# Rebalancing of the opening and the conv layernorm: vector loads on the ACT queue, four transpose banks, squares summed on GpSimd, more last-block taps on the PE, weight splits moved

A Trainium2 kernel in raw Bass, reviewed for correctness before it was run.

## The reference

~~~python
import jax, jax.numpy as jnp
from jax import lax
import numpy as np
D_MODEL = 1024
BATCH = 1
SEQ = 512
DEPTH = 2
CHUNK = 64
N_MIXERS = 2
N_HEADS = 16
HEAD_DIM = D_MODEL // N_HEADS
D_FF = 4 * D_MODEL
CONV_WIDTH = 31
Q_BLOCK = 128
RMS_EPS = 1e-6
LN_EPS = 1e-5
MASK_VALUE = -1e30
N_CONV_LAYERS = (DEPTH + 1) // 2
N_ATTN_LAYERS = DEPTH // 2
kernel_name = "hybrid_conformer_conv_fox_sqrelu_sandwich"
def rmsnorm(x, g):
    xf = x.astype(jnp.float32)
    y = xf * lax.rsqrt(jnp.mean(jnp.square(xf), axis=-1, keepdims=True) + RMS_EPS)
    return (y * g.astype(jnp.float32)).astype(x.dtype)
def layernorm(x, g, b):
    xf = x.astype(jnp.float32)
    mu = jnp.mean(xf, axis=-1, keepdims=True)
    var = jnp.mean(jnp.square(xf - mu), axis=-1, keepdims=True)
    y = (xf - mu) * lax.rsqrt(var + LN_EPS)
    return (y * g.astype(jnp.float32) + b.astype(jnp.float32)).astype(x.dtype)
def conformer_conv(h, pw1_w, pw1_b, dw_w, dw_b, ln_g, ln_b, pw2_w, pw2_b):
    a = h @ pw1_w + pw1_b
    u, gate = jnp.split(a, 2, axis=-1)
    u = u * jax.nn.sigmoid(gate)
    y = lax.conv_general_dilated(
        u, dw_w[:, None, :],
        window_strides=(1,),
        padding=((CONV_WIDTH - 1, 0),),
        dimension_numbers=("NWC", "WIO", "NWC"),
        feature_group_count=D_MODEL) + dw_b
    y = layernorm(y, ln_g, ln_b)
    y = jax.nn.silu(y)
    return y @ pw2_w + pw2_b
def forgetting_attention(h, w_in, b_f, w_o):
    B, S, _ = h.shape
    proj = h @ w_in
    q = proj[..., :D_MODEL]
    k = proj[..., D_MODEL:2 * D_MODEL]
    v = proj[..., 2 * D_MODEL:3 * D_MODEL]
    f_logit = proj[..., 3 * D_MODEL:].astype(jnp.float32) + b_f.astype(jnp.float32)
    log_f = jax.nn.log_sigmoid(f_logit)
    F = jnp.cumsum(log_f, axis=1).transpose(0, 2, 1)
    def heads(t):
        return t.reshape(B, S, N_HEADS, HEAD_DIM).transpose(0, 2, 1, 3)
    q, k, v = heads(q), heads(k), heads(v)
    n_blocks = S // Q_BLOCK
    qb = q.reshape(B, N_HEADS, n_blocks, Q_BLOCK, HEAD_DIM).transpose(2, 0, 1, 3, 4)
    Fq = F.reshape(B, N_HEADS, n_blocks, Q_BLOCK).transpose(2, 0, 1, 3)
    kpos = jnp.arange(S)
    scale = HEAD_DIM ** -0.5
    def attend(args):
        q_blk, f_blk, blk = args
        qpos = blk * Q_BLOCK + jnp.arange(Q_BLOCK)
        s = jnp.einsum("bhqd,bhkd->bhqk", q_blk, k,
                       preferred_element_type=jnp.float32) * scale
        s = s + (f_blk[..., None] - F[:, :, None, :])
        s = jnp.where(kpos[None, :] <= qpos[:, None], s, MASK_VALUE)
        p = jax.nn.softmax(s, axis=-1)
        return jnp.einsum("bhqk,bhkd->bhqd", p.astype(v.dtype), v)
    o = lax.map(attend, (qb, Fq, jnp.arange(n_blocks)))
    o = o.transpose(1, 0, 3, 2, 4).reshape(B, S, D_MODEL)
    return o @ w_o
def sqrelu_mlp(h, w_up, w_down):
    return jnp.square(jax.nn.relu(h @ w_up)) @ w_down
def setup_inputs(seed: int = 0) -> dict:
    key = jax.random.key(seed)
    ks = jax.random.split(key, 20)
    f32 = jnp.float32
    D, H = D_MODEL, N_HEADS
    nrm = lambda k, shape, s: jax.random.normal(k, shape, f32) * s
    return {
        "x": jax.random.normal(ks[0], (BATCH, SEQ, D), f32),
        "g_mix_pre": 1.0 + nrm(ks[1], (DEPTH, D), 0.02),
        "g_mix_post": 1.0 + nrm(ks[2], (DEPTH, D), 0.02),
        "g_ffn_pre": 1.0 + nrm(ks[3], (DEPTH, D), 0.02),
        "g_ffn_post": 1.0 + nrm(ks[4], (DEPTH, D), 0.02),
        "conv_pw1_w": nrm(ks[5], (N_CONV_LAYERS, D, 2 * D), D ** -0.5),
        "conv_pw1_b": nrm(ks[6], (N_CONV_LAYERS, 2 * D), 0.02),
        "conv_dw_w": nrm(ks[7], (N_CONV_LAYERS, CONV_WIDTH, D), CONV_WIDTH ** -0.5),
        "conv_dw_b": nrm(ks[8], (N_CONV_LAYERS, D), 0.02),
        "conv_ln_g": 1.0 + nrm(ks[9], (N_CONV_LAYERS, D), 0.02),
        "conv_ln_b": nrm(ks[10], (N_CONV_LAYERS, D), 0.02),
        "conv_pw2_w": nrm(ks[11], (N_CONV_LAYERS, D, D), D ** -0.5),
        "conv_pw2_b": nrm(ks[12], (N_CONV_LAYERS, D), 0.02),
        "attn_w_in": nrm(ks[13], (N_ATTN_LAYERS, D, 3 * D + H), D ** -0.5),
        "attn_b_f": 1.0 + nrm(ks[14], (N_ATTN_LAYERS, H), 0.5),
        "attn_w_o": nrm(ks[15], (N_ATTN_LAYERS, D, D), D ** -0.5),
        "mlp_w_up": nrm(ks[16], (DEPTH, D, D_FF), D ** -0.5),
        "mlp_w_down": nrm(ks[17], (DEPTH, D_FF, D), D_FF ** -0.5),
    }
def reference(x, g_mix_pre, g_mix_post, g_ffn_pre, g_ffn_post,
              conv_pw1_w, conv_pw1_b, conv_dw_w, conv_dw_b, conv_ln_g, conv_ln_b,
              conv_pw2_w, conv_pw2_b, attn_w_in, attn_b_f, attn_w_o,
              mlp_w_up, mlp_w_down):
    for i in range(DEPTH):
        j = i // N_MIXERS
        h = rmsnorm(x, g_mix_pre[i])
        if i % N_MIXERS == 0:
            m = conformer_conv(h, conv_pw1_w[j], conv_pw1_b[j], conv_dw_w[j], conv_dw_b[j],
                               conv_ln_g[j], conv_ln_b[j], conv_pw2_w[j], conv_pw2_b[j])
        else:
            m = forgetting_attention(h, attn_w_in[j], attn_b_f[j], attn_w_o[j])
        x = x + rmsnorm(m, g_mix_post[i])
        h = rmsnorm(x, g_ffn_pre[i])
        x = x + rmsnorm(sqrelu_mlp(h, mlp_w_up[i], mlp_w_down[i]), g_ffn_post[i])
    return x
_drawn_inputs = setup_inputs
def setup_inputs(seed=0):
    import zlib
    import numpy as np
    out = dict(_drawn_inputs(seed))
    spreads = {}
    factors = {'g_mix_post': 2.866,
     'g_ffn_pre': 3.336,
     'g_ffn_post': 10.733,
     'conv_pw1_b': 3.153,
     'conv_ln_g': 2.83,
     'conv_ln_b': 3.283,
     'conv_pw2_b': 4.759}
    for name, (base, spread) in spreads.items():
        noise = np.random.default_rng([zlib.crc32(name.encode()), seed]).standard_normal(out[name].shape)
        drawn = base * np.exp(spread * noise) if base else spread * noise
        out[name] = __import__('jax').numpy.asarray(drawn.astype(out[name].dtype))
    for name, factor in factors.items():
        out[name] = (out[name] * factor).astype(out[name].dtype)
    return out
~~~

## The kernel before

This version passed the check below.

Parts that the change does not touch are left out, as marked.

~~~python
import concourse.bass as bass
from concourse import mybir
F32 = mybir.dt.float32
F32R = mybir.dt.float32r
ALU = mybir.AluOpType
ACT = mybir.ActivationFunctionType
ds = bass.ds
P = 128
D = 1024
S = 512
KB = D // P
TB = S // P
FF = 4 * D
HEADS = 16
HD = D // HEADS
PAIRS = HEADS // 2
W = 31
PADW = S + W + 1
PE_TAPS = 12
DVE_TAPS = W - PE_TAPS
MORE_TAPS = 4
WARM_SQ, WARM_ROOT, WARM_NORM, WARM_TAPS, WARM_SUB = 4, 5, 13, 4, 10
MASK = 1e30
RMS_EPS = 1e-6
LN_EPS = 1e-5
N_PW1 = 0
N_PW2 = N_PW1 + 4
N_MLP0 = N_PW2 + 2
N_ATT = N_MLP0 + 16
N_WO = N_ATT + PAIRS
N_MLP1 = N_WO + 2
STEPS = N_MLP1 + 16
V_MIX_PRE, V_MIX_POST, V_FFN_PRE, V_FFN_POST = 0, 2, 4, 6
V_PW1B, V_DWB, V_LNG, V_LNB, V_PW2B, V_DW = 8, 10, 11, 12, 13, 14
V_ROWS = V_DW + W
ST_PRE = ("pre0", "pre1", "pre2", "pre3")
ST_POST = ("post0", "post1", "post2", "post3")
ST_VAR = "var"
NTH = {name: n + 1 for n, name in enumerate(
    ["pre0", "var", "post0", "pre1", "post1", "pre2", "post2", "pre3", "post3"])}
RINV_NTH = {name: n + 1 for n, name in enumerate(["pre0", "pre1", "pre2", "pre3"])}
SEQ = [("P", 0), ("P", 1), ("S", 0), ("S", 1), ("V", 0), ("P", 2), ("S", 2), ("S", 3), ("P", 3),
# ... lines 43 to 46 left out
PARTS_OF_P = 12
def build(nc, x, g_mix_pre, g_mix_post, g_ffn_pre, g_ffn_post, conv_pw1_w, conv_pw1_b, conv_dw_w,
# ... lines 49 to 52 left out
    nc.alloc_sbuf_tensor("slab", [P, (nc.sbuf_usable_end - nc.sbuf_base - 256) // 4], F32)
    def put(name, shape, dt, where=None):
        n = 4
        for s in shape[1:]:
# ... lines 57 to 114 left out
    FZ, FB, FABS, FEXP, FLN, FLOG, FCUM, FONE = range(8)
# ... lines 116 to 133 left out
    psum = nc.alloc_psum_tensor("psum", [P, 8, 512], F32)
    STAT, SCORE, TRP, OUTP = 6, 4, (6, 3), 7
    sem_names = (
        "x_loaded0 x_loaded1 x_loaded2 x_loaded3 vec_loaded wf_loaded raw0 raw1 consts zeroed "
        "vt_done vec_ready xt_done xt_copied "
        "w_hi0 w_hi1 w_ready0 w_ready1 unit0 unit1 "
        "h_hi h_ready p_sq p_sum stat root irms_done spread bcast rinv_done "
        "m_done m_sq m_sum m_zero t1_done x_done "
        "glu_t glu_g glu_s glu_u u_hi u_ready dw_hi dw_lo diag conv_done tap_act tap acc y_done y_sum "
        "mean c_sub c_sq c_sum c_nrm c_silu c_hi c_ready "
        "up_evac up_sq up_hi a_ready dn_evac "
        "wf_zero wf_hi wf_ready f_done f_z f_b f_abs f_exp f_ln f_log f_cum f_hi f_lo f_one f_rows f_base f_ready sel "
        "pr_evac q_hi q_ready k_hi k_ready vtr v_hi v_ready "
        "sc_done sc_seen sc_evac ex_done rc_done p_ready t_done p_hi pt_ready pv_done o_hi o_ready "
        "out_tr out_copied stored"
    ).split()
    s = {n: nc.alloc_semaphore(n) for n in sem_names}
    raw = (s["raw0"], s["raw1"])
    w_hi = (s["w_hi0"], s["w_hi1"])
    w_ready = (s["w_ready0"], s["w_ready1"])
    unit = (s["unit0"], s["unit1"])
    def flat(ap):
        return ap.rearrange("p a b -> p (a b)")
    def vcol(row, k):
        if isinstance(k, int):
            return vec[:, k, row:row + 1]
# ... lines 160 to 169 left out
    with nc.Block() as block:
        @block.sync
        def _(sp):
            def load(n, r, parts):
                if not (isinstance(n, int) and n == 0):
                    sp.wait_ge(w_ready[r], 2 * n)
                for dst, src in parts:
                    sp.dma_start(dst, src).then_inc(raw[r], 16)
            def by_rows(w, r, col):
                wr = w.rearrange("(k p) f -> p k f", p=P)
                c = col if isinstance(col, int) else None
                sl = slice(c, c + 2 * P) if c is not None else ds(col, 2 * P)
                return [(wraw[:, r, 4 * k:4 * k + 4, :], wr[:, 4 * k:4 * k + 4, sl]) for k in range(2)]
            def by_cols(w, r, cols):
                wr = w.rearrange("(k p) f -> p k f", p=P)
                return [(wraw[:, r, :, P * c:P * c + P], wr[:, :, ds(cols[c], P)]) for c in range(2)]
            xr = x[0].rearrange("(q p) d -> p q d", p=P)
            for c in range(4):
                cols = slice(c * 2 * P, (c + 1) * 2 * P)
                sp.dma_start(xin[:, :, cols], xr[:, :, cols]).then_inc(s[f"x_loaded{c}"], 16)
            rows = [(V_MIX_PRE, 2, g_mix_pre), (V_MIX_POST, 2, g_mix_post), (V_FFN_PRE, 2, g_ffn_pre),
                    (V_FFN_POST, 2, g_ffn_post),
                    (V_PW1B, 2, conv_pw1_b.rearrange("a (b d) -> (a b) d", b=2)), (V_DWB, 1, conv_dw_b),
                    (V_LNG, 1, conv_ln_g), (V_LNB, 1, conv_ln_b), (V_PW2B, 1, conv_pw2_b),
                    (V_DW, W, conv_dw_w[0])]
            for row, n, src in rows:
                sp.dma_start(vrows[row:row + n, :], src).then_inc(s["vec_loaded"], 16)
            for n in range(1):
                for r in range(2):
                    load(n, r, by_cols(conv_pw1_w[0], r, [(2 * n + r) * P, D + (2 * n + r) * P]))
            sp.wait_ge(s["zeroed"], 1)
            for g in range(4):
                sp.dma_start(bf[32 * g:32 * g + HEADS, :],
                             attn_b_f.rearrange("a h -> h a")).then_inc(s["wf_loaded"], 16)
            sp.dma_start(wfraw[:, :, :],
                         attn_w_in[0].rearrange("(k p) f -> p k f", p=P)[:, :, 3 * D:3 * D + HEADS]
# ... lines 206 to 233 left out
            for k in range(0, KB, 2):
                sp.wait_ge(s["out_copied"], k + 2)
                sp.dma_start(od[:, :, k * P:(k + 2) * P],
                             outsb[:, :, k * P:(k + 2) * P]).then_inc(s["stored"], 16)
            sp.wait_ge(s["stored"], 16 * (KB // 2))
        @block.gpsimd
        def _(pool):
            g = nc.gpsimd
            g.memset(bf[:, :], 0.0).then_inc(s["zeroed"], 1)
            g.memset(ident[:, :], 0.0).then_inc(s["consts"], 1)
            g.memset(ones[:, :], 1.0).then_inc(s["consts"], 1)
            g.memset(eps[:, 0:1], RMS_EPS).then_inc(s["consts"], 1)
            g.memset(eps[:, 1:2], LN_EPS).then_inc(s["consts"], 1)
            pool.wait_ge(s["consts"], 1)
            g.affine_select(out=ident[:, :], in_=ident[:, :], compare_op=ALU.not_equal, fill=1.0, base=0,
                            pattern=[[-1, P]], channel_multiplier=1).then_inc(s["consts"], 1)
            g.memset(upad[:, :, :], 0.0).then_inc(s["consts"], 1)
            g.memset(onehot[:, :], 0.0).then_inc(s["sel"], 1)
            for q in range(4):
                pool.wait_ge(s["sel"], q + 1)
                g.affine_select(out=onehot[:, :], in_=onehot[:, :], compare_op=ALU.not_equal, fill=1.0,
                                base=-32 * q, pattern=[[-1, HEADS]],
                                channel_multiplier=1).then_inc(s["sel"], 1)
            def y_total(j):
                pool.wait_ge(s["y_done"], j + 1)
                pool.wait_ge(s["y_sum"], j + 1)
                yb = blk(y, j)
                g.tensor_tensor(sumsq[:, :], sumsq[:, :], yb, ALU.add).then_inc(s["y_sum"], 1)
            def add_squares(v):
                for k in range(KB - 1):
                    pool.wait_ge(s["p_sq"], KB * v + k + 1)
                    sq = tmp[:, 2 + k % 2, :]
                    if k == 0:
                        g.tensor_copy(sumsq[:, :], sq).then_inc(s["p_sum"], 1)
                    else:
                        pool.wait_ge(s["p_sum"], 7 * v + k)
                        g.tensor_tensor(sumsq[:, :], sumsq[:, :], sq, ALU.add).then_inc(s["p_sum"], 1)
            add_squares(0)
            pool.wait_ge(s["rinv_done"], 1)
            g.memset(sumsq[:, :], 0.0).then_inc(s["y_sum"], 1)
            with pool.Fori(0, KB - 1) as i:
                y_total(i)
            add_squares(1)
            pool.wait_ge(unit[1], 2 * (N_MLP0 + 15) + 4)
            g.memset(wfhi[:, :, :].bitcast(F32), 0.0).then_inc(s["wf_zero"], 1)
            g.memset(wflo[:, :, :].bitcast(F32), 0.0).then_inc(s["wf_zero"], 1)
            pool.wait_ge(s["wf_loaded"], 80)
            pool.wait_ge(s["wf_zero"], 2)
            wsrc = wfraw[:, :, :]
            for q in range(4):
                g.tensor_copy(wfhi[:, :, 32 * q:32 * q + HEADS], wsrc).then_inc(s["wf_hi"], 1)
                pool.wait_ge(s["wf_hi"], q + 1)
                g.tensor_tensor(wflo[:, :, 32 * q:32 * q + HEADS], wsrc,
                                wfhi[:, :, 32 * q:32 * q + HEADS].bitcast(F32),
# ... lines 288 to 293 left out
            g.memset(causal[:, :], 0.0).then_inc(s["f_base"], 1)
            pool.wait_ge(s["f_base"], 5)
            g.affine_select(out=causal[:, S - P:S], in_=causal[:, S - P:S], compare_op=ALU.is_ge,
                            fill=MASK, base=0, pattern=[[-1, P]],
                            channel_multiplier=1).then_inc(s["f_base"], 1)
            add_squares(2)
            pool.wait_ge(s["f_rows"], 4)
            def head_rows(h, hh):
                oh = onehot[:, h:h + 1] if isinstance(h, int) else onehot[:, ds(h, 1)]
                g.tensor_tensor(lhsF[:, hh, :], lhsB[:, :], oh.broadcast_to([P, S]),
                                ALU.mult).then_inc(s["f_ready"], 1)
            pool.wait_ge(s["sel"], 5)
            for hh in range(2):
                head_rows(hh, hh)
            with pool.Fori(1, PAIRS) as p:
                for hh in range(2):
                    pool.wait_ge(s["sc_done"], 8 * p + (4 * hh - 4))
                    head_rows(2 * p + hh, hh)
            add_squares(3)
        @block.tensor
        def _(pe):
# ... lines 315 to 317 left out
            pe.sem_inc(s["pv_done"], 1)
            def product(bank, u, kb, xhi, xlo, start, stop, cols=None):
                o = psum[:, bank, :]
                pe.matmul(o, whi[:, u, kb, :], xhi, start=start, stop=False)
                pe.matmul(o, whi[:, u, kb, :], xlo, start=False, stop=False)
                return pe.matmul(o, wlo[:, u, kb, :], xhi, start=False, stop=stop)
            def weights(n, u):
                pe.wait_ge(w_ready[u // 2], 2 * n + (1 + u % 2))
            def keep_warm(n, bank=OUTP):
                for _ in range(n):
                    pe.matmul(psum[:, bank, 0:P], ones[:, :], ones[:, :], start=True, stop=True)
            def first_step(n, ready, count, v=None):
                for u in range(4):
                    weights(n, u)
                for kb in range(KB - 2):
                    pe.wait_ge(ready, count + kb + 1)
                    for u in range(4):
                        product(u, u, kb, hhi[:, kb, :], hlo[:, kb, :], kb == 0, False)
                pe.wait_ge(ready, count + KB)
                for u in range(4):
                    for kb in (KB - 2, KB - 1):
                        mm = product(u, u, kb, hhi[:, kb, :], hlo[:, kb, :], False, kb == KB - 1)
                    mm.then_inc(unit[u // 2], 1)
                    if v is not None and u == 1:
                        pre_columns(v)
                    if v is not None and u == 2:
                        broadcast(NTH[ST_PRE[v]])
            def whole_unit(n, u, xh=hhi, xl=hlo):
                weights(n, u)
                for kb in range(KB):
                    mm = product(u, u, kb, xh[:, kb, :], xl[:, kb, :], kb == 0, kb == KB - 1)
                mm.then_inc(unit[u // 2], 1)
            def columns(src, first, last):
                for q in range(TB):
                    mm = pe.matmul(psum[:, STAT, q:q + 1], src[:, q * P:(q + 1) * P], ones[:, 0:1],
                                   start=first and q == 0, stop=last, skip_group_check=True)
                return mm
            def broadcast(idx):
                pe.wait_ge(s["spread"], idx)
                pe.matmul(psum[:, STAT, :], ones[:, :], tmp[:, 0, :], start=True,
                          stop=True).then_inc(s["bcast"], 1)
            def pre_columns(v):
                pe.wait_ge(s["p_sum"], 7 * (v + 1))
                columns(sumsq, True, False)
                pe.wait_ge(s["p_sq"], KB * (v + 1))
                columns(tmp[:, 3, :], False, True).then_inc(s["stat"], 1)
            def post_stat(b):
                keep_warm(WARM_SQ)
                pe.wait_ge(s["m_sum"], 7 * b + 9)
                columns(sumsq, True, False)
                pe.wait_ge(s["m_sq"], KB * (b + 1))
                columns(tmp[:, 3, :], False, True).then_inc(s["stat"], 1)
                keep_warm(WARM_ROOT)
                broadcast(NTH[ST_POST[b]])
                keep_warm(WARM_NORM)
            pe.wait_ge(s["consts"], 6)
            pe.wait_ge(s["vec_loaded"], 160)
            for k in range(KB):
                t = pe.transpose(psum[:, 7, k * V_ROWS:(k + 1) * V_ROWS], vrows[0:V_ROWS, k * P:(k + 1) * P],
                                 ident[0:V_ROWS, 0:V_ROWS])
            t.then_inc(s["vt_done"], 1)
            for k in range(KB):
                pe.wait_ge(s[f"x_loaded{k // 2}"], 16)
                if k >= 3:
                    pe.wait_ge(s["xt_copied"], k - 2)
                for q in range(TB):
                    t = pe.transpose(psum[:, 4 + k % 3, q * P:(q + 1) * P], xin[:, q, k * P:(k + 1) * P],
                                     ident[:, :])
                t.then_inc(s["xt_done"], 1)
            def conv(j, r, more=0):
                pe.wait_ge(s["u_ready"], j + 1)
                pe.wait_ge(s["diag"], j + 1)
                if not (isinstance(j, int) and j < 2):
                    pe.wait_ge(s["y_done"], j - 1)
                o = psum[:, 4 + r, :]
                taps = [(r, k, DVE_TAPS + k) for k in range(PE_TAPS)]
                taps += [(1 - r, k, DVE_TAPS - more + k) for k in range(more)]
                for k, (slot, at_, t) in enumerate(taps):
                    if k == PE_TAPS:
                        pe.wait_ge(s["diag"], KB + 1)
                    dh, dl = diaghi[:, slot, at_, :], diaglo[:, slot, at_, :]
                    xh, xl = uhi[:, r, t:t + S], ulo[:, r, t:t + S]
                    pe.matmul(o, dh, xh, start=k == 0, stop=False)
                    pe.matmul(o, dh, xl, start=False, stop=False)
                    mm = pe.matmul(o, dl, xh, start=False, stop=k == len(taps) - 1)
                mm.then_inc(s["conv_done"], 1)
            first_step(N_PW1, s["h_ready"], 0, 0)
            conv(0, 0)
            with pe.Fori(1, 4) as i:
                for r in range(2):
                    pe.wait_ge(s["glu_u"], 2 * i + (r - 1))
                    for u in (2 * r, 2 * r + 1):
                        whole_unit(N_PW1 + i, u)
                    conv(2 * i + (r - 1), 1 - r)
            conv(KB - 1, 1, MORE_TAPS)
            pe.wait_ge(s["y_sum"], KB)
            pe.matmul(psum[:, STAT, :], ones[:, :], sumsq[:, :], start=True, stop=False)
            keep_warm(WARM_TAPS)
            pe.wait_ge(s["y_done"], KB)
            pe.matmul(psum[:, STAT, :], ones[:, :], y[:, KB - 1, :], start=False,
                      stop=True).then_inc(s["mean"], 1)
            keep_warm(WARM_SUB, 0)
            for k in range(KB):
                pe.wait_ge(s["c_sq"], k + 1)
                sq = tmp[:, k % 4, :]
                for q in range(TB):
                    mm = pe.matmul(psum[:, 7, q:q + 1], sq[:, q * P:(q + 1) * P], ones[:, 0:1],
                                   start=k == 0 and q == 0, stop=k == KB - 1, skip_group_check=True)
                mm.then_inc(s["c_sum"], 1)
                keep_warm(1 if k < KB - 1 else WARM_ROOT, 0)
            broadcast(NTH[ST_VAR])
            keep_warm(WARM_NORM, 0)
            first_step(N_PW2, s["c_ready"], 0)
            for u in range(4):
                pe.wait_ge(s["m_done"], u + 3)
                whole_unit(N_PW2 + 1, u)
            post_stat(0)
            def mlp(l, n0, v, b):
                for half in range(2):
# ... lines 437 to 449 left out
                    with pe.Fori(0, 4) as i:
                        n = n0 + 8 * half + 4 + i
                        for u in range(4):
# ... lines 453 to 459 left out
                            for kb in range(KB):
                                a = 8 * kg + kb
                                mm = product(4 + f, u, kb, ahi[:, a, :], alo[:, a, :],
                                             kg == 0 and kb == 0, kg == 1 and kb == KB - 1)
                            mm.then_inc(unit[u // 2], 1)
                post_stat(b)
            mlp(0, N_MLP0, 1, 1)
# ... lines 467 to 475 left out
            for kb in range(KB - 2):
                pe.wait_ge(s["h_ready"], 2 * KB + kb + 1)
                gate_product(kb)
                for u in range(3):
                    product(u, u, kb, hhi[:, kb, :], hlo[:, kb, :], kb == 0, False)
            pe.wait_ge(s["h_ready"], 3 * KB)
            for kb in (KB - 2, KB - 1):
                mm = gate_product(kb)
            mm.then_inc(s["f_done"], 1)
            pre_columns(2)
            for u in range(3):
                for kb in (KB - 2, KB - 1):
                    mm = product(u, u, kb, hhi[:, kb, :], hlo[:, kb, :], False, kb == KB - 1)
                mm.then_inc(unit[u // 2], 2 if u == 2 else 1)
                if u == 0:
                    broadcast(NTH[ST_PRE[2]])
            def attention(p, project, fill=None):
                for what, i in SEQ:
                    hh, j = i // 4, i % 4
# ... lines 495 to 519 left out
                    if what == "P" and project:
# ... lines 521 to 527 left out
                        if part == 3:
                            mm.then_inc(unit[u // 2], 2 if u == 2 else 1)
                    if what == "T":
                        pe.wait_ge(s["p_ready"], 8 * p + (i + 1))
# ... lines 532 to 539 left out
                    if what == "O":
# ... lines 541 to 543 left out
                        for kb in range(TB):
# ... lines 545 to 548 left out
                            mm = pe.matmul(o, vlo[:, kb, :], ph, start=False, stop=kb == TB - 1)
                        mm.then_inc(s["pv_done"], 1)
            with pe.Fori(0, PAIRS - 2) as p:
                attention(p, True)
# ... lines 553 to 560 left out
            for u in range(3):
                product(u, u, KB - 1, ohi[:, KB - 1, :], olo[:, KB - 1, :], False,
                        True).then_inc(unit[u // 2], 1)
            whole_unit(N_WO, 3, ohi, olo)
            for u in range(4):
# ... lines 566 to 578 left out
        def _(act):
            a = nc.scalar
            def split_hi(n, u, single=False):
                r, c = u // 2, u % 2
                act.wait_ge(raw[r], 32 * n + 32)
# ... lines 584 to 586 left out
            def done(n, u):
                act.wait_ge(unit[u // 2], 2 * n + (3 + u % 2))
            def square(src, k, sem_in, count, sem_free, free, sem_out, buf=None):
                act.wait_ge(sem_in, count)
                if free is not None:
                    act.wait_ge(sem_free, free)
                a.activation(tmp[:, 2 + k % 2 if buf is None else buf, :], src, ACT.Square).then_inc(sem_out, 1)
            def pre_norm(v, row, x_sem, x_count, also=None):
                for k in range(KB):
                    act.wait_ge(x_sem, x_count + k + 1)
                    a.activation(hhi[:, k, :], xT[:, k, :], ACT.Identity,
                                 scale=vcol(row, k)).then_inc(s["h_hi"], 1)
                    square(xT[:, k, :], k, x_sem, x_count + k + 1, s["p_sum"],
                           7 * v + k - 1 if k > 1 else None, s["p_sq"])
                    if also:
                        also(k)
            def root(idx, e=0, bank=STAT):
                if idx == ST_VAR:
                    act.wait_ge(s["c_sum"], KB)
                else:
                    act.wait_ge(s["stat"], NTH[idx] - (NTH[idx] > NTH[ST_VAR]))
                a.activation(rms[:, :], psum[:, bank, 0:TB], ACT.Sqrt, scale=1.0 / D,
                             bias=eps[:, e:e + 1]).then_inc(s["root"], 1)
            def fetch_table(n, func):
                a.activation(unused[:, n:n + 1], eps[:, 0:1], func)
            def keep_row(idx):
                act.wait_ge(s["bcast"], NTH[idx])
                a.activation(rinv[:, :], psum[:, STAT, :], ACT.Copy).then_inc(s["rinv_done"], 1)
            def diagonals(j, r, more=False):
                for k in range(MORE_TAPS if more else PE_TAPS):
                    for dst, src in ((diaghi, dwhi), (diaglo, dwlo)):
                        c = k + (0 if more else MORE_TAPS)
                        col = src[:, j, c:c + 1] if isinstance(j, int) else flat(src[:, ds(j, 1), c:c + 1])
                        i_ = a.activation(dst[:, r, k, :], ident[:, :], ACT.Identity,
                                          scale=col.bitcast(F32))
                i_.then_inc(s["diag"], 1)
            act.wait_ge(s["vec_ready"], 1)
            a.activation(dwhi[:, :, :], vec[:, :, V_DW + DVE_TAPS - MORE_TAPS:V_DW + W],
                         ACT.Copy).then_inc(s["dw_hi"], 1)
            pre_norm(0, V_MIX_PRE, s["xt_copied"], 0, lambda k: k < 4 and split_hi(0, k))
            act.wait_ge(s["dw_lo"], 1)
            diagonals(0, 0)
            root(ST_PRE[0])
            fetch_table(0, ACT.Sigmoid)
            keep_row(ST_PRE[0])
            def conv_step(n, last=False):
                for r in range(2):
                    j = 2 * n + r
                    act.wait_ge(s["glu_g"], j + 1)
# ... lines 636 to 643 left out
                    a.activation(blk(y, j), upad[:, r, 0:S], ACT.Identity, scale=vcol(V_DW, j),
                                 bias=vcol(V_DWB, j)).then_inc(s["tap_act"], 1)
                    a.activation(acc1[:, r, :], upad[:, r, 1:1 + S], ACT.Identity,
                                 scale=vcol(V_DW + 1, j)).then_inc(s["tap_act"], 1)
                    for c in range(2):
                        split_hi(n + 1, 2 * r + c)
# ... lines 650 to 652 left out
                        diagonals(j + 1, 1 - r)
            conv_step(0)
            with act.Fori(1, 3) as i:
                conv_step(i)
            conv_step(3, last=True)
            act.wait_ge(s["conv_done"], KB - 1)
            diagonals(KB - 1, 0, True)
            fetch_table(1, ACT.Sqrt)
            for k in range(KB):
                square(y[:, k, :], k, s["c_sub"], k + 1, s["c_sum"], k - 3 if k > 3 else None,
                       s["c_sq"], buf=k % 4)
            root(ST_VAR, 1, 7)
            for k in range(KB):
                act.wait_ge(s["c_nrm"], k + 1)
                if k >= 2:
                    act.wait_ge(s["c_ready"], k - 1)
                a.activation(tmp[:, k % 2, :], y[:, k, :], ACT.Silu, scale=vcol(V_LNG, k),
                             bias=vcol(V_LNB, k)).then_inc(s["c_silu"], 1)
                act.wait_ge(s["c_silu"], k + 1)
                a.activation(hhi[:, k, :], tmp[:, k % 2, :], ACT.Copy).then_inc(s["c_hi"], 1)
            def mixer_out(n0, b, dst, bias_row):
                for i in range(2):
# ... lines 675 to 690 left out
            mixer_out(N_PW2, 0, m, V_PW2B)
            def mlp(l, n0, b, last):
                v = 1 if l == 0 else 3
                pre_norm(v, V_FFN_PRE + l, s["x_done"], KB * (b - 1))
# ... lines 695 to 699 left out
                for half in range(2):
                    q = 2 * l + half
                    def up(i, first=False):
                        for u in range(4):
                            act.wait_ge(s["up_sq"], 4 * i + (16 * q + u + 1))
# ... lines 705 to 780 left out
            def attention(p, project, units):
                for what, i in SEQ:
# ... lines 783 to 808 left out
                    if what == "O":
                        act.wait_ge(s["pv_done"], 2 * p + (i + 2))
                        rows = slice(HD * i, HD * i + HD)
                        dst = ohi[rows, p, :] if isinstance(p, int) else flat(ohi[rows, ds(p, 1), :])
                        a.activation(dst, psum[rows, OUTP, :], ACT.Copy).then_inc(s["o_hi"], 1)
            with act.Fori(0, PAIRS - 2) as p:
                attention(p, True, 3)
# ... lines 816 to 826 left out
        def _(dve):
            d = nc.vector
            def split_lo(n, u, single=False):
                r, c = u // 2, u % 2
                dve.wait_ge(w_hi[r], 2 * n + (2 if single else 1 + c))
# ... lines 832 to 834 left out
            def done(n, u):
                dve.wait_ge(unit[u // 2], 2 * n + (3 + u % 2))
            def h_lo(v, row, k):
                dve.wait_ge(s["h_hi"], KB * v + k + 1)
                d.scalar_tensor_tensor(hlo[:, k, :], xT[:, k, :], vcol(row, k), hhi[:, k, :].bitcast(F32),
                                       ALU.mult, ALU.subtract).then_inc(s["h_ready"], 1)
            def add_square(k, sem_in, count, sem_out, prev):
                dve.wait_ge(sem_in, count)
                if k == 0:
                    d.tensor_copy(sumsq[:, :], tmp[:, 2 + k % 2, :]).then_inc(sem_out, 1)
                else:
                    dve.wait_ge(sem_out, prev)
                    d.tensor_tensor(sumsq[:, :], sumsq[:, :], tmp[:, 2 + k % 2, :],
                                    ALU.add).then_inc(sem_out, 1)
            def inverse(idx):
                dve.wait_ge(s["root"], NTH[idx])
                d.reciprocal(irms[:, :], rms[:, :]).then_inc(s["irms_done"], 1)
                dve.wait_ge(s["irms_done"], NTH[idx])
                idb = ident[:, :].rearrange("p (a c) -> p a c", a=1).broadcast_to([P, TB, P])
                col = irms[:, :].rearrange("p (a c) -> p a c", c=1).broadcast_to([P, TB, P])
                d.tensor_tensor(tmp[:, 0, :].rearrange("p (a c) -> p a c", c=P), idb, col,
                                ALU.mult).then_inc(s["spread"], 1)
            d.sem_inc(s["m_done"], 2)
            d.sem_inc(s["m_sum"], 2)
            d.sem_inc(s["sc_evac"], 2)
            d.sem_inc(s["pt_ready"], 2)
            d.sem_inc(s["o_ready"], 1)
            d.sem_inc(s["pr_evac"], 3)
            dve.wait_ge(s["vt_done"], 1)
            d.tensor_copy(flat(vec[:, :, :]), psum[:, 7, 0:KB * V_ROWS]).then_inc(s["vec_ready"], 1)
            for k in range(KB + 1):
                if k < KB:
                    dve.wait_ge(s["xt_done"], k + 1)
                    d.tensor_copy(xT[:, k, :], psum[:, 4 + k % 3, :]).then_inc(s["xt_copied"], 1)
                if k >= 1:
                    h_lo(0, V_MIX_PRE, k - 1)
                if 1 <= k <= 4:
                    split_lo(0, k - 1)
            dve.wait_ge(s["dw_hi"], 1)
            d.tensor_tensor(dwlo[:, :, :], vec[:, :, V_DW + DVE_TAPS - MORE_TAPS:V_DW + W], dwhi[:, :, :].bitcast(F32),
                            ALU.subtract).then_inc(s["dw_lo"], 1)
            inverse(ST_PRE[0])
            def tap(j, r, t):
                dst = blk(y, j) if t % 2 == 0 else acc1[:, r, :]
                if t < 4:
                    dve.wait_ge(s["tap_act"], 2 * j + (t - 1))
                else:
                    dve.wait_ge(s["tap"], (DVE_TAPS - 2) * j + (t - 3))
                d.scalar_tensor_tensor(dst, upad[:, r, t:t + S], vcol(V_DW + t, j), dst, ALU.mult,
                                       ALU.add).then_inc(s["tap"], 1)
            def gates(n, r):
                j = 2 * n + r
                if isinstance(j, int) and j == 0:
                    dve.wait_ge(s["rinv_done"], RINV_NTH[ST_PRE[0]])
                done(N_PW1 + n, 2 * r + 1)
                if not (isinstance(j, int) and j == 0):
# ... lines 891 to 895 left out
            def gated(j, r):
# ... lines 897 to 902 left out
                d.scalar_tensor_tensor(upad[:, r, W - 1:W - 1 + S], tmp[:, 2, :], vcol(V_PW1B, j),
                                       tmp[:, 1, :], ALU.add, ALU.mult).then_inc(s["glu_u"], 1)
            def u_lo(j, r):
                dve.wait_ge(s["u_hi"], j + 1)
                d.tensor_tensor(ulo[:, r, :], upad[:, r, :], uhi[:, r, :].bitcast(F32),
                                ALU.subtract).then_inc(s["u_ready"], 1)
            def join(j, r, less=0):
                dve.wait_ge(s["tap"], (DVE_TAPS - 2) * (j + 1) - less)
                d.tensor_tensor(acc1[:, r, :], acc1[:, r, :], blk(y, j), ALU.add).then_inc(s["acc"], 1)
            def finish(j, r):
                dve.wait_ge(s["acc"], j + 1)
# ... lines 914 to 916 left out
            def conv_block(n, r, between=None):
# ... lines 918 to 922 left out
                if not (isinstance(j, int) and j == 0):
                    finish(j - 1, 1 - r)
                u_lo(j, r)
                for t in range(2, DVE_TAPS):
                    tap(j, r, t)
                    if t == DVE_TAPS // 2:
                        split_lo(n + 1, 2 * r)
                    if between:
                        between(t)
                split_lo(n + 1, 2 * r + 1)
            for r in range(2):
                conv_block(0, r)
            with dve.Fori(1, 3) as i:
                for r in range(2):
                    conv_block(i, r)
            def last_gates(t):
                if t == 10:
                    gates(3, 1)
                if t == 11:
                    gated(KB - 1, 1)
                if t == 12:
                    u_lo(KB - 1, 1)
            conv_block(3, 0, last_gates)
            join(KB - 2, 0)
            finish(KB - 2, 0)
            for t in range(2, DVE_TAPS - MORE_TAPS):
                tap(KB - 1, 1, t)
                if t < 4:
                    split_lo(N_PW2, t)
            join(KB - 1, 1, MORE_TAPS)
            finish(KB - 1, 1)
            dve.wait_ge(s["mean"], 1)
            for k in range(KB):
                d.scalar_tensor_tensor(y[:, k, :], psum[:, STAT, :], -1.0 / D, y[:, k, :], ALU.mult,
                                       ALU.add).then_inc(s["c_sub"], 1)
            inverse(ST_VAR)
            dve.wait_ge(s["bcast"], NTH[ST_VAR])
            for k in range(KB + 1):
                if k < KB:
                    d.tensor_tensor(y[:, k, :], y[:, k, :], psum[:, STAT, :], ALU.mult
                                    ).then_inc(s["c_nrm"], 1)
                if k >= 1:
                    dve.wait_ge(s["c_hi"], k)
                    d.tensor_tensor(hlo[:, k - 1, :], tmp[:, (k - 1) % 2, :], hhi[:, k - 1, :].bitcast(F32),
                                    ALU.subtract).then_inc(s["c_ready"], 1)
            def mixer_out(n0, b):
                for i in range(2):
                    for u in range(4):
                        k = 4 * i + u
                        if k < KB - 1:
                            add_square(k, s["m_sq"], KB * b + k + 1, s["m_sum"], 7 * b + k + 2)
                            split_lo(n0 + i + 1, u)
            def boundary(b, row_post, v, row_pre, n_next=None):
                inverse(ST_POST[b])
                if b in (0, 2):
                    split_lo(N_MLP0 if b == 0 else N_MLP1, 3)
                dve.wait_ge(s["bcast"], NTH[ST_POST[b]])
                src = mbuf(b)
                for k in range(KB + 1):
                    c = KB * b + k
                    if k < KB:
                        if c >= 2:
                            dve.wait_ge(s["x_done"], c - 1)
                        d.scalar_tensor_tensor(tmp[:, k % 2, :], src[:, k, :], vcol(row_post, k),
                                               psum[:, STAT, :], ALU.mult, ALU.mult).then_inc(s["t1_done"], 1)
                        dve.wait_ge(s["t1_done"], c + 1)
                        d.tensor_tensor(xT[:, k, :], xT[:, k, :], tmp[:, k % 2, :],
                                        ALU.add).then_inc(s["x_done"], 1)
                    if k >= 1 and v is not None:
                        h_lo(v, row_pre, k - 1)
                if v is not None:
# ... lines 994 to 996 left out
                    if v != 2:
                        split_lo(n_next, 1)
                    dve.wait_ge(s["rinv_done"], RINV_NTH[ST_PRE[v]])
            mixer_out(N_PW2, 0)
            boundary(0, V_MIX_POST, 1, V_FFN_PRE, N_MLP0 + 1)
            def mlp(l, n0, b, last):
                for half in range(2):
                    q = 2 * l + half
# ... lines 1005 to 1190 left out
_INS = ["x", "g_mix_pre", "g_mix_post", "g_ffn_pre", "g_ffn_post", "conv_pw1_w", "conv_pw1_b",
        "conv_dw_w", "conv_dw_b", "conv_ln_g", "conv_ln_b", "conv_pw2_w", "conv_pw2_b", "attn_w_in",
        "attn_b_f", "attn_w_o", "mlp_w_up", "mlp_w_down"]
def kernel(**inputs):
# ... lines 1195 to 1200 left out
    for name in _INS:
        a = np.ascontiguousarray(inputs[name])
        arrays[f"in_{name}"] = a
        args.append(nc.dram_tensor(f"in_{name}", a.shape, mb.dt.from_np(a.dtype),
                                   kind="ExternalInput").ap())
    args.append(nc.dram_tensor("out_x", (1, S, D), F32, kind="ExternalOutput").ap())
# ... lines 1207 to 1210 left out
~~~

## The change

The change shortens the critical path at the start of the kernel and around the conv layernorm. Small vectors load from the ACT queue, input transposes rotate over four PSUM banks, and the first RMS statistic and its broadcast are issued inside the first projection. GpSimd now sums all eight squares of each pre-norm and three of the eight variance squares, so the PE runs fewer column matmuls. The last conv block moves two more taps from VectorE to the PE, and three weight splits wait until after the mean subtraction.

~~~diff
--- before.py
+++ after.py
@@ -17,9 +17,9 @@
 W = 31
 PADW = S + W + 1
 PE_TAPS = 12
 DVE_TAPS = W - PE_TAPS
-MORE_TAPS = 4
+MORE_TAPS = 6
 WARM_SQ, WARM_ROOT, WARM_NORM, WARM_TAPS, WARM_SUB = 4, 5, 13, 4, 10
 MASK = 1e30
 RMS_EPS = 1e-6
 LN_EPS = 1e-5
@@ -139,9 +139,9 @@
         "w_hi0 w_hi1 w_ready0 w_ready1 unit0 unit1 "
         "h_hi h_ready p_sq p_sum stat root irms_done spread bcast rinv_done "
         "m_done m_sq m_sum m_zero t1_done x_done "
         "glu_t glu_g glu_s glu_u u_hi u_ready dw_hi dw_lo diag conv_done tap_act tap acc y_done y_sum "
-        "mean c_sub c_sq c_sum c_nrm c_silu c_hi c_ready "
+        "mean c_sub c_sq c_sum c_add c_nrm c_silu c_hi c_ready "
         "up_evac up_sq up_hi a_ready dn_evac "
         "wf_zero wf_hi wf_ready f_done f_z f_b f_abs f_exp f_ln f_log f_cum f_hi f_lo f_one f_rows f_base f_ready sel "
         "pr_evac q_hi q_ready k_hi k_ready vtr v_hi v_ready "
         "sc_done sc_seen sc_evac ex_done rc_done p_ready t_done p_hi pt_ready pv_done o_hi o_ready "
@@ -186,15 +186,8 @@
             xr = x[0].rearrange("(q p) d -> p q d", p=P)
             for c in range(4):
                 cols = slice(c * 2 * P, (c + 1) * 2 * P)
                 sp.dma_start(xin[:, :, cols], xr[:, :, cols]).then_inc(s[f"x_loaded{c}"], 16)
-            rows = [(V_MIX_PRE, 2, g_mix_pre), (V_MIX_POST, 2, g_mix_post), (V_FFN_PRE, 2, g_ffn_pre),
-                    (V_FFN_POST, 2, g_ffn_post),
-                    (V_PW1B, 2, conv_pw1_b.rearrange("a (b d) -> (a b) d", b=2)), (V_DWB, 1, conv_dw_b),
-                    (V_LNG, 1, conv_ln_g), (V_LNB, 1, conv_ln_b), (V_PW2B, 1, conv_pw2_b),
-                    (V_DW, W, conv_dw_w[0])]
-            for row, n, src in rows:
-                sp.dma_start(vrows[row:row + n, :], src).then_inc(s["vec_loaded"], 16)
             for n in range(1):
                 for r in range(2):
                     load(n, r, by_cols(conv_pw1_w[0], r, [(2 * n + r) * P, D + (2 * n + r) * P]))
             sp.wait_ge(s["zeroed"], 1)
@@ -259,21 +252,26 @@
                 pool.wait_ge(s["y_sum"], j + 1)
                 yb = blk(y, j)
                 g.tensor_tensor(sumsq[:, :], sumsq[:, :], yb, ALU.add).then_inc(s["y_sum"], 1)
             def add_squares(v):
-                for k in range(KB - 1):
+                for k in range(KB):
                     pool.wait_ge(s["p_sq"], KB * v + k + 1)
                     sq = tmp[:, 2 + k % 2, :]
                     if k == 0:
                         g.tensor_copy(sumsq[:, :], sq).then_inc(s["p_sum"], 1)
                     else:
-                        pool.wait_ge(s["p_sum"], 7 * v + k)
+                        pool.wait_ge(s["p_sum"], KB * v + k)
                         g.tensor_tensor(sumsq[:, :], sumsq[:, :], sq, ALU.add).then_inc(s["p_sum"], 1)
             add_squares(0)
             pool.wait_ge(s["rinv_done"], 1)
             g.memset(sumsq[:, :], 0.0).then_inc(s["y_sum"], 1)
             with pool.Fori(0, KB - 1) as i:
                 y_total(i)
+            pool.wait_ge(s["c_sq"], 4)
+            g.tensor_tensor(sumsq[:, :], tmp[:, 1, :], tmp[:, 3, :], ALU.add).then_inc(s["c_add"], 1)
+            pool.wait_ge(s["c_add"], 1)
+            pool.wait_ge(s["c_sq"], 6)
+            g.tensor_tensor(sumsq[:, :], sumsq[:, :], tmp[:, 1, :], ALU.add).then_inc(s["c_add"], 1)
             add_squares(1)
             pool.wait_ge(unit[1], 2 * (N_MLP0 + 15) + 4)
             g.memset(wfhi[:, :, :].bitcast(F32), 0.0).then_inc(s["wf_zero"], 1)
             g.memset(wflo[:, :, :].bitcast(F32), 0.0).then_inc(s["wf_zero"], 1)
@@ -325,15 +323,20 @@
                 pe.wait_ge(w_ready[u // 2], 2 * n + (1 + u % 2))
             def keep_warm(n, bank=OUTP):
                 for _ in range(n):
                     pe.matmul(psum[:, bank, 0:P], ones[:, :], ones[:, :], start=True, stop=True)
-            def first_step(n, ready, count, v=None):
+            def first_step(n, ready, count, v=None, early=False):
                 for u in range(4):
                     weights(n, u)
                 for kb in range(KB - 2):
                     pe.wait_ge(ready, count + kb + 1)
                     for u in range(4):
                         product(u, u, kb, hhi[:, kb, :], hlo[:, kb, :], kb == 0, False)
+                    if early and kb == KB - 4:
+                        pre_columns(v)
+                if early:
+                    broadcast(NTH[ST_PRE[v]])
+                    v = None
                 pe.wait_ge(ready, count + KB)
                 for u in range(4):
                     for kb in (KB - 2, KB - 1):
                         mm = product(u, u, kb, hhi[:, kb, :], hlo[:, kb, :], False, kb == KB - 1)
@@ -346,22 +349,20 @@
                 weights(n, u)
                 for kb in range(KB):
                     mm = product(u, u, kb, xh[:, kb, :], xl[:, kb, :], kb == 0, kb == KB - 1)
                 mm.then_inc(unit[u // 2], 1)
-            def columns(src, first, last):
+            def columns(src, first, last, bank=STAT):
                 for q in range(TB):
-                    mm = pe.matmul(psum[:, STAT, q:q + 1], src[:, q * P:(q + 1) * P], ones[:, 0:1],
+                    mm = pe.matmul(psum[:, bank, q:q + 1], src[:, q * P:(q + 1) * P], ones[:, 0:1],
                                    start=first and q == 0, stop=last, skip_group_check=True)
                 return mm
             def broadcast(idx):
                 pe.wait_ge(s["spread"], idx)
                 pe.matmul(psum[:, STAT, :], ones[:, :], tmp[:, 0, :], start=True,
                           stop=True).then_inc(s["bcast"], 1)
             def pre_columns(v):
-                pe.wait_ge(s["p_sum"], 7 * (v + 1))
-                columns(sumsq, True, False)
-                pe.wait_ge(s["p_sq"], KB * (v + 1))
-                columns(tmp[:, 3, :], False, True).then_inc(s["stat"], 1)
+                pe.wait_ge(s["p_sum"], KB * (v + 1))
+                columns(sumsq, True, True).then_inc(s["stat"], 1)
             def post_stat(b):
                 keep_warm(WARM_SQ)
                 pe.wait_ge(s["m_sum"], 7 * b + 9)
                 columns(sumsq, True, False)
@@ -377,12 +378,14 @@
                                  ident[0:V_ROWS, 0:V_ROWS])
             t.then_inc(s["vt_done"], 1)
             for k in range(KB):
                 pe.wait_ge(s[f"x_loaded{k // 2}"], 16)
-                if k >= 3:
-                    pe.wait_ge(s["xt_copied"], k - 2)
+                if k == 3:
+                    pe.wait_ge(s["vec_ready"], 1)
+                if k >= 4:
+                    pe.wait_ge(s["xt_copied"], k - 3)
                 for q in range(TB):
-                    t = pe.transpose(psum[:, 4 + k % 3, q * P:(q + 1) * P], xin[:, q, k * P:(k + 1) * P],
+                    t = pe.transpose(psum[:, 4 + k % 4, q * P:(q + 1) * P], xin[:, q, k * P:(k + 1) * P],
                                      ident[:, :])
                 t.then_inc(s["xt_done"], 1)
             def conv(j, r, more=0):
                 pe.wait_ge(s["u_ready"], j + 1)
@@ -400,9 +403,9 @@
                     pe.matmul(o, dh, xh, start=k == 0, stop=False)
                     pe.matmul(o, dh, xl, start=False, stop=False)
                     mm = pe.matmul(o, dl, xh, start=False, stop=k == len(taps) - 1)
                 mm.then_inc(s["conv_done"], 1)
-            first_step(N_PW1, s["h_ready"], 0, 0)
+            first_step(N_PW1, s["h_ready"], 0, 0, early=True)
             conv(0, 0)
             with pe.Fori(1, 4) as i:
                 for r in range(2):
                     pe.wait_ge(s["glu_u"], 2 * i + (r - 1))
@@ -416,16 +419,15 @@
             pe.wait_ge(s["y_done"], KB)
             pe.matmul(psum[:, STAT, :], ones[:, :], y[:, KB - 1, :], start=False,
                       stop=True).then_inc(s["mean"], 1)
             keep_warm(WARM_SUB, 0)
-            for k in range(KB):
+            for k in (0, 2, 4, 6, 7):
                 pe.wait_ge(s["c_sq"], k + 1)
-                sq = tmp[:, k % 4, :]
-                for q in range(TB):
-                    mm = pe.matmul(psum[:, 7, q:q + 1], sq[:, q * P:(q + 1) * P], ones[:, 0:1],
-                                   start=k == 0 and q == 0, stop=k == KB - 1, skip_group_check=True)
-                mm.then_inc(s["c_sum"], 1)
-                keep_warm(1 if k < KB - 1 else WARM_ROOT, 0)
+                columns(tmp[:, k % 4, :], k == 0, False, 7).then_inc(s["c_sum"], 1)
+                keep_warm(1, 0)
+            pe.wait_ge(s["c_add"], 2)
+            columns(sumsq, False, True, 7).then_inc(s["c_sum"], 1)
+            keep_warm(WARM_ROOT, 0)
             broadcast(NTH[ST_VAR])
             keep_warm(WARM_NORM, 0)
             first_step(N_PW2, s["c_ready"], 0)
             for u in range(4):
@@ -596,14 +598,14 @@
                     act.wait_ge(x_sem, x_count + k + 1)
                     a.activation(hhi[:, k, :], xT[:, k, :], ACT.Identity,
                                  scale=vcol(row, k)).then_inc(s["h_hi"], 1)
                     square(xT[:, k, :], k, x_sem, x_count + k + 1, s["p_sum"],
-                           7 * v + k - 1 if k > 1 else None, s["p_sq"])
+                           KB * v + k - 1 if k > 1 else None, s["p_sq"])
                     if also:
                         also(k)
             def root(idx, e=0, bank=STAT):
                 if idx == ST_VAR:
-                    act.wait_ge(s["c_sum"], KB)
+                    act.wait_ge(s["c_sum"], 6)
                 else:
                     act.wait_ge(s["stat"], NTH[idx] - (NTH[idx] > NTH[ST_VAR]))
                 a.activation(rms[:, :], psum[:, bank, 0:TB], ACT.Sqrt, scale=1.0 / D,
                              bias=eps[:, e:e + 1]).then_inc(s["root"], 1)
@@ -619,12 +621,20 @@
                         col = src[:, j, c:c + 1] if isinstance(j, int) else flat(src[:, ds(j, 1), c:c + 1])
                         i_ = a.activation(dst[:, r, k, :], ident[:, :], ACT.Identity,
                                           scale=col.bitcast(F32))
                 i_.then_inc(s["diag"], 1)
+            rows = [(V_MIX_PRE, 2, g_mix_pre), (V_MIX_POST, 2, g_mix_post), (V_FFN_PRE, 2, g_ffn_pre),
+                    (V_FFN_POST, 2, g_ffn_post),
+                    (V_PW1B, 2, conv_pw1_b.rearrange("a (b d) -> (a b) d", b=2)), (V_DWB, 1, conv_dw_b),
+                    (V_LNG, 1, conv_ln_g), (V_LNB, 1, conv_ln_b), (V_PW2B, 1, conv_pw2_b),
+                    (V_DW, W, conv_dw_w[0])]
+            for row, n, src in rows:
+                act.dma_start(vrows[row:row + n, :], src).then_inc(s["vec_loaded"], 16)
             act.wait_ge(s["vec_ready"], 1)
             a.activation(dwhi[:, :, :], vec[:, :, V_DW + DVE_TAPS - MORE_TAPS:V_DW + W],
                          ACT.Copy).then_inc(s["dw_hi"], 1)
-            pre_norm(0, V_MIX_PRE, s["xt_copied"], 0, lambda k: k < 4 and split_hi(0, k))
+            pre_norm(0, V_MIX_PRE, s["xt_copied"], 0,
+                     lambda k: [split_hi(0, u) for u in range(0 if k else 4)])
             act.wait_ge(s["dw_lo"], 1)
             diagonals(0, 0)
             root(ST_PRE[0])
             fetch_table(0, ACT.Sigmoid)
@@ -658,9 +668,10 @@
             act.wait_ge(s["conv_done"], KB - 1)
             diagonals(KB - 1, 0, True)
             fetch_table(1, ACT.Sqrt)
             for k in range(KB):
-                square(y[:, k, :], k, s["c_sub"], k + 1, s["c_sum"], k - 3 if k > 3 else None,
+                free = {4: ("c_sum", 1), 5: ("c_add", 1), 6: ("c_sum", 2), 7: ("c_add", 1)}.get(k)
+                square(y[:, k, :], k, s["c_sub"], k + 1, free and s[free[0]], free and free[1],
                        s["c_sq"], buf=k % 4)
             root(ST_VAR, 1, 7)
             for k in range(KB):
                 act.wait_ge(s["c_nrm"], k + 1)
@@ -861,16 +872,17 @@
             d.sem_inc(s["o_ready"], 1)
             d.sem_inc(s["pr_evac"], 3)
             dve.wait_ge(s["vt_done"], 1)
             d.tensor_copy(flat(vec[:, :, :]), psum[:, 7, 0:KB * V_ROWS]).then_inc(s["vec_ready"], 1)
-            for k in range(KB + 1):
+            for k in range(KB + 3):
                 if k < KB:
                     dve.wait_ge(s["xt_done"], k + 1)
-                    d.tensor_copy(xT[:, k, :], psum[:, 4 + k % 3, :]).then_inc(s["xt_copied"], 1)
-                if k >= 1:
-                    h_lo(0, V_MIX_PRE, k - 1)
-                if 1 <= k <= 4:
-                    split_lo(0, k - 1)
+                    d.tensor_copy(xT[:, k, :], psum[:, 4 + k % 4, :]).then_inc(s["xt_copied"], 1)
+                if k == 3:
+                    for u in range(4):
+                        split_lo(0, u)
+                if k >= 3:
+                    h_lo(0, V_MIX_PRE, k - 3)
             dve.wait_ge(s["dw_hi"], 1)
             d.tensor_tensor(dwlo[:, :, :], vec[:, :, V_DW + DVE_TAPS - MORE_TAPS:V_DW + W], dwhi[:, :, :].bitcast(F32),
                             ALU.subtract).then_inc(s["dw_lo"], 1)
             inverse(ST_PRE[0])
@@ -928,9 +940,10 @@
                     if t == DVE_TAPS // 2:
                         split_lo(n + 1, 2 * r)
                     if between:
                         between(t)
-                split_lo(n + 1, 2 * r + 1)
+                if not between:
+                    split_lo(n + 1, 2 * r + 1)
             for r in range(2):
                 conv_block(0, r)
             with dve.Fori(1, 3) as i:
                 for r in range(2):
@@ -946,16 +959,16 @@
             join(KB - 2, 0)
             finish(KB - 2, 0)
             for t in range(2, DVE_TAPS - MORE_TAPS):
                 tap(KB - 1, 1, t)
-                if t < 4:
-                    split_lo(N_PW2, t)
             join(KB - 1, 1, MORE_TAPS)
             finish(KB - 1, 1)
             dve.wait_ge(s["mean"], 1)
             for k in range(KB):
                 d.scalar_tensor_tensor(y[:, k, :], psum[:, STAT, :], -1.0 / D, y[:, k, :], ALU.mult,
                                        ALU.add).then_inc(s["c_sub"], 1)
+            for u in (1, 2, 3):
+                split_lo(N_PW2, u)
             inverse(ST_VAR)
             dve.wait_ge(s["bcast"], NTH[ST_VAR])
             for k in range(KB + 1):
                 if k < KB:
~~~

## The check

The check is the build for the chip, then a run in the instruction-level simulator with its race detector on. The run must end, and the outputs must be finite and agree with the reference within bounds. The ways it can end:

A. it passes
B. a data race: two accesses to the same memory (SBUF, PSUM or DRAM) that nothing orders, a PSUM bank conflict among them
C. a semaphore race: a wait that different increments can meet, or an increment or clear that is not ordered with a wait and can change what the wait sees
D. deadlock or hang: instructions wait on each other for ever, whether the build finds the cycle, the simulator stops, or the run times out
E. NaN or inf turns up in an output or on the way
F. wrong values: finite, but they differ from the reference by more than the check allows
G. a read of memory that was never written or still holds another tile's data, or an access out of bounds
H. the build refuses the kernel: no space, an operand or instruction that the hardware rules do not allow, or a check of the builder such as low-precision accumulation
I. the chip stops the program with an error

## The review, before the run

**Variance sum (`c_sq`, `c_sum`, `c_add`, tmp, `sumsq`).** This is the most reworked protocol.
- PE sums squares 0, 2, 4, 6 and 7. GpSimd sums 1, 3 and 5, so each square is counted once.
- `c_sum` reaches 5 + 1 = 6, which `root` waits for.
- ACT reuses tmp[0] at k=4 after `c_sum` 1, when PE has read square 0. It reuses tmp[2] at k=6 after `c_sum` 2, when PE has read square 2.
- It reuses tmp[1] at k=5 and tmp[3] at k=7 after `c_add` 1, when GpSimd has read both.
- There is no cycle. `c_add` 1 needs only `c_sq` 4, and squares 0 to 3 have no free wait.
- GpSimd overwrites `sumsq` after the mean matmul read it. The chain is `mean`, `c_sub`, `c_sq`, and the reading matmul precedes the one that raises `mean` on PE.
- The later DVE write of `sumsq` follows `m_sq`. ACT raises that after `root` has waited for `c_sum` 6.

**Pre-norm sums (`p_sum`).** GpSimd makes 8 increments per norm. The visible waits agree: `KB * v + k`, `KB * v + k - 1` and `KB * (v + 1)`. The eighth square in tmp[3] is now read by GpSimd, and `stat` still follows that read through the `p_sum` wait. Any unseen wait still using 7 per norm would be stale, but none is visible.

**`columns(sumsq, True, True)`.** Only q=0 has start, which clears the written bits of the whole bank. Columns 1 to 3 then overwrite. The Trainium skill's PSUM page says the last-matmul flag has no effect on the bits, so stop on q=0 is harmless. The call keeps `skip_group_check=True`.

**Early statistic.** `pre_columns(0)` writes bank 6, where transpose k=6 landed. `p_sum` 8 implies `p_sq` 8, which implies `xt_copied` 8, so DVE has finished reading. `broadcast` then needs `spread`, which needs DVE's loop, `dw_lo`, ACT's diagonals and `root`. None of these needs the PE's last two k blocks, so there is no deadlock. `v = None` prevents a second statistic.

**Transpose banks.** Bank `4 + k % 4` is reused after `xt_copied >= k - 3`, which is the copy of block k-4. Bank 7 first holds the vector transposes, and `if k == 3: pe.wait_ge(s["vec_ready"], 1)` orders that reuse.

**DVE opening loop.** `range(KB + 3)` gives `h_lo` for 0 to 7, so `h_ready` reaches 8. At k=3 DVE waits for the four weight halves that ACT writes at its k=0. ACT needs only `xt_copied` 1 and the raw loads by then.

**Vector loads.** Ten DMAs of 16 make 160, the value PE waits for. They are issued before ACT's wait on `vec_ready`, so ACT does not block itself. The local `rows` in `attention` does not collide.

**Taps.** VectorE runs t=2..12, 11 taps. The total is 7×17 + 11 = 130, and `join` waits for 17×8 − 6 = 130. Extra PE taps are 13..18 and the ordinary ones 19..30. `diagonals` indexes `c = k` or `k + 6` in an 18-column slice starting at tap 13, so they match. Slot 0 is rewritten after `conv_done` 7, when conv 6 has finished with it.

**Moved splits.** For `N_PW2`, u=0 stays at t=9 in `conv_block(3, 0)`. The `between` guard drops u=1 there, and u=1, 2, 3 run after the subtraction. Each runs exactly once. PE first needs them in `first_step(N_PW2, ...)`, and SP's next load waits on `w_ready`. Nothing before `mean` waits for them.

**Space.** Two extra columns in `dwhi` and `dwlo` cost 64 bytes per partition each. Their `put` lines are not shown. A hard-coded 16 would mismatch the 18-column source, and a tight slab could run out.

**Numerics.** Only the order of summation changes, and two more taps use the existing hi/lo products.

**Least trust:** the unseen allocation of `dwhi`/`dwlo`, then unseen uses of `p_sum`.

A 87%, B 4%, C 1%, D 2%, E 0.5%, F 2%, G 1%, H 2%, I 0.5%.

Forecast: A

## The result

The version passed the check.

## Which parts matter

Each of these was run through the same check:

- the change without its part at lines 404 to 600 (from `first_step(N_PW1, s["h_ready"], 0, 0)`) of the kernel before: failed with a data race ("RaceCondition: Single-core race (core 0) / WRITE(tmp_90) without proper synchronization with prior op READ(tmp_90) which is PE instruction #757, but this WRITE is only synchronized with PE instructions through #755. / Prior Instruction I-1193 :  PE Matmult wait:S[c_sq]>=2 out=[dt.float32@psum_set+3584:[[4096, 128], [1, 1]]] in=[dt.float32@ones_95_set:[[128, 128], [1, 1]], dt.float32@tmp_90_set+512:[[2048, 128], [1, 128]]] start_tensor_calc=False stop_tensor_calc=False tile_size=(128, 128) tile_position=(0, 0) ")

## Why

**Slots of the variance squares.** ACT writes eight squares into four slots of `tmp` with `buf=k % 4`. Each overwrite must follow the read of that slot's own reader. The new PE loop `for k in (0, 2, 4, 6, 7):` raises `c_sum` to 1 after square 0 and to 2 after square 2. GpSimd raises `c_add` to 1 after reading tmp[1] and tmp[3].

The table `{4: ("c_sum", 1), 5: ("c_add", 1), 6: ("c_sum", 2), 7: ("c_add", 1)}` names exactly these events. Squares 4 and 6 wait for PE, and squares 5 and 7 wait for GpSimd.

The run with lines 404 to 600 put back shows how tightly the table and the PE loop belong together. The old loop makes PE read every square, tmp[1] included. ACT's free wait before square 5 is still `c_add` 1, and that says nothing of PE's read of square 1. The race report fits:
- The PE read waits for `S[c_sq]>=2` and takes `tmp_90_set+512`, which is the start of slot 1.
- Its output at `psum_set+3584` is bank 7.
- The write is ordered only through PE instruction #755. In the old loop the last column of square 0, which raises `c_sum` to 1, is followed by one `keep_warm` matmul and then the first column of square 1. That spacing matches #755 and #757.

**Later writes to those slots.** DVE's `inverse` writes tmp[0], and the Silu activations write tmp[0] and tmp[1]. Both lie behind `act.wait_ge(s["c_sum"], 6)`. The sixth increment comes after `pe.wait_ge(s["c_add"], 2)`, so PE and GpSimd have read every square by then. A wait for 5 would have let `root` read bank 7 before the GpSimd part was added (not run).

**`sumsq`.** Its first variance write needs `c_sq` 4. That follows `c_sub`, which follows `mean`, so both mean matmuls have finished. The second add waits for `c_add` 1 and `c_sq` 6.

**Pre-norm counts.** `add_squares` now gives eight increments per norm. The GpSimd wait, the ACT free wait and `pre_columns` all use `KB`. An ACT wait left at `7 * v + k - 1` would be too weak from v = 1 onward. The run above also put that line back, but its report concerns the variance slots, so this slip was not shown alone.

**Early broadcast.** PE issues `pre_columns(0)` after kb = 4 and the broadcast after kb = 5. In code order PE waits for `p_sum`, raises `stat`, waits for `spread`, and only then reaches blocks 6 and 7. ACT, GpSimd and DVE reach `spread` without those two blocks, so nothing waits in a ring.

**Opening banks and taps.** Transposes use `4 + k % 4` and wait for `xt_copied` at k − 3. Bank 7 waits for `vec_ready` at k = 3. The tap count is 7 × 17 + 11 = 130, which `join` expects as 17 × 8 − 6. A wrong `less` would have given a hang or an early join (not run).

**What is open.** Only one part was taken out, and it contains several edits. No run shows whether the ACT-queue loads, the fourth bank, the moved splits or `early` are needed. The `put` lines of `dwhi` and `dwlo` are not printed; the pass shows only that six extra taps caused no failure.

## On a chip

The pass gives no time on a chip, so any gain from the new order is unmeasured. Issuing the vector loads from ACT saves sequencer issue time but adds no DMA bandwidth, because the Trainium skill's page "DMA: Bandwidth & Descriptors" says that all issuing engines share the same 16 DMA engines.

## The review in hindsight

The forecast was right. The deciding step was matching each slot's reuse to its new reader: "It reuses tmp[1] at k=5 and tmp[3] at k=7 after `c_add` 1, when GpSimd has read both." The run with the old PE loop broke at this pairing, on slot 1.

The counts of 6 for `c_sum`, 8 per norm for `p_sum` and 130 for `tap` were worked with numbers and hold.

One gap is real. The review followed the slots only through the squares and did not check the later writes, `inverse` into tmp[0] and Silu into tmp[0] and tmp[1]. The line `act.wait_ge(s["c_sum"], 6)` together with PE's `c_add` 2 wait closes them.

It placed least trust in the `dwhi` and `dwlo` allocation, whose lines are left out. The one run with a part removed says nothing about that allocation; it concerns the variance slots, which the review took first and called the most reworked protocol.

## What to carry to other kernels

When part of a reduction moves to another engine, list for each buffer slot who reads it now, and check that the next writer waits on that reader's semaphore, directly or through a chain of waits that includes it. A wait that names the new reader does not protect the old reader's read if the old reader still reads the slot and no chain of waits behind it includes that read, as the run with the old PE loop showed. Change the reading loop, the free waits and the final count as one unit.
